# A change to a kernel

A Trainium2 kernel in Tile for eight cores. Each change is traced through the code before it is run; then its result is given, and at the end why.

## The inputs

From the reference program:

~~~python
D_MODEL = 2048
BATCH = 1
SEQ = 512
DEPTH = 1
N_META = 16
CONV_K = 4
GDN_HEADS = 8
GDN_DK = 128
GDN_DV = 128
GDN_CHUNK = 64
GLA_HEADS = 4
GLA_DK = 128
GLA_DV = 256
GLA_CHUNK = 16
GLA_GATE_RANK = 16
GLA_GATE_NORMALIZER = 16.0
GDN_QK = GDN_HEADS * GDN_DK
GDN_V = GDN_HEADS * GDN_DV
GLA_QK = GLA_HEADS * GLA_DK
GLA_V = GLA_HEADS * GLA_DV
MIX_WIDTH = GDN_V + GLA_V
D_FF = -(-8 * D_MODEL // (3 * 256)) * 256
IN_SPLITS = (2 * GDN_QK + GDN_V, GDN_V, GDN_HEADS, GDN_HEADS, GLA_QK, GLA_QK, GLA_V, GLA_V, GLA_GATE_RANK)
D_IN = sum(IN_SPLITS)
IN_OFFSETS = tuple(int(i) for i in np.cumsum(IN_SPLITS)[:-1])
NORM_EPS = 1e-6
kernel_name = "hybrid_gdn_gla_meta_block"
_first_inputs = setup_float32
_narrow_inputs = setup_float32
~~~

The reference program's inputs, by name, type and shape, before any split over the cores:

~~~text
x: bfloat16 [1, 512, 2048]
meta_tokens: bfloat16 [16, 2048]
attn_norm_w: bfloat16 [1, 2048]
w_in: bfloat16 [1, 2048, 7200]
gdn_conv_w: bfloat16 [1, 4, 3072]
gdn_a_log: bfloat16 [1, 8]
gdn_dt_bias: bfloat16 [1, 8]
gdn_norm_w: bfloat16 [1, 128]
gla_gate_w2: bfloat16 [1, 16, 512]
gla_gate_b: bfloat16 [1, 512]
gla_norm_w: bfloat16 [1, 256]
w_out: bfloat16 [1, 2048, 2048]
ffn_norm_w: bfloat16 [1, 2048]
w_gate: bfloat16 [1, 2048, 5632]
w_up: bfloat16 [1, 2048, 5632]
w_down: bfloat16 [1, 5632, 2048]
final_norm_w: bfloat16 [2048]
~~~

## The kernel

This version passes the check below. Parts that the changes do not touch are left out, as marked.

~~~python
from concourse import mybir
import concourse.bass as bass
F32, BF, U16 = mybir.dt.float32, mybir.dt.bfloat16, mybir.dt.uint16
ALU = mybir.AluOpType
AF = mybir.ActivationFunctionType
ALL = ("core_a", "core_b", "hbm")
QUAD = ("core_a", "core_b")
GROUPS = [list(range(8))]
def input_shard_spec():
    return {
        "gdn_a_log": (None, ALL),
        "gdn_dt_bias": (None, ALL),
        "gla_gate_w2": (None, None, QUAD),
        "gla_gate_b": (None, QUAD),
        "ffn_norm_w": (None, ALL),
        "final_norm_w": (ALL,),
# ... lines 17 to 23 stand in the diff
    V, A, P, T = nc.vector, nc.scalar, nc.gpsimd, nc.tensor
    EPS = 1e-6
    pid = nc.partition_id()
    lh = pid // 2
    hf = pid % 2
    HALF = [(0, 272), (272, 256)]
    CH = [[0, 1, 2], [3, 4]]
    import contextlib
# ... lines 32 to 48 stand in the diff
        def pj(shape, dt=F32):
            return pt(shape, "pj", dt)
        def pl(shape, dt=F32):
            return pt(shape, "pl", dt)
        act = A.activation
        def rsqrt(dst, src, scale, ln, post=None):
            act(ln, src, AF.Ln, scale=scale, bias=eps_t[0 : src.shape[0]])
            if post is None:
                act(dst, ln, AF.Exp, scale=-0.5)
            else:
                act(dst, ln, AF.Exp, scale=-0.5, bias=post)
        def sigmoid(x, n):
            c = tmp([128, n], BF, "sc")
            V.tensor_scalar_max(c[:], x, -40.0)
            e = tmp([128, n], F32, "se")
            act(e[:], c[:], AF.Exp, scale=-1.0)
            act(e[:], e[:], AF.Ln, bias=1.0)
# ... lines 66 to 73 stand in the diff
        w2 = sb([17, 128], BF, "w2")
        w_s = sb([128, 16, 32], BF, "w_s")
        xin = ins["x"][0].rearrange("(t p) d -> p t d", p=128)
        w_in = ins["w_in"][0].rearrange("(k p) c -> p k c", p=128)
        S = nc.sync
# ... lines 79 to 85 stand in the diff
        A.dma_start(out=rows[12:13], in_=ins["gdn_norm_w"][:, :])
        A.dma_start(out=rows[13:14], in_=ins["gla_norm_w"][:, bass.ds(hf * 128, 128)])
        A.dma_start(out=rows[14:16], in_=ins["ffn_norm_w"][0].rearrange("(k p) -> k p", p=128))
        def load_w(name, off, width=128):
            t = sb([128, 16, width], BF, name)
            S.dma_start(out=t[:], in_=w_in[:, :, off])
            return t
        w_k = load_w("w_k", bass.ds(pid * 128 + 1024, 128))
        w_q = load_w("w_q", bass.ds(pid * 128, 128))
        w_v = load_w("w_v", bass.ds(pid * 128 + 2048, 128))
        S.dma_start(out=w_s[:, :, 0:16], in_=w_in[:, :, 7184:7200])
        S.dma_start(out=w_s[:, :, 16:32], in_=w_in[:, :, 4096:4112])
        S.dma_start(out=sc2[:, 0:1], in_=ins["gdn_a_log"][0:1, 0:1].broadcast_to([128, 1]))
        S.dma_start(out=sc2[:, 1:2], in_=ins["gdn_dt_bias"][0:1, 0:1].broadcast_to([128, 1]))
        S.dma_start(out=x_sb[2][:], in_=xin[:, 2])
        S.dma_start(out=x_sb[3][:], in_=xin[:, 3])
        w_z = load_w("w_z", bass.ds(pid * 128 + 3072, 128))
        S.dma_start(out=w2[0:16], in_=ins["gla_gate_w2"][0])
        S.dma_start(out=w2[16:17], in_=ins["gla_gate_b"][:, :])
        w_gk = load_w("w_gk", bass.ds(lh * 128 + 4624, 128))
        w_gq = load_w("w_gq", bass.ds(lh * 128 + 4112, 128))
        w_gv = sb([128, 16, 2, 128], BF, "w_gv")
        S.dma_start(out=w_gv[:, :, 0], in_=w_in[:, :, bass.ds(pid * 128 + 5136, 128)])
        S.dma_start(out=w_gv[:, :, 1], in_=w_in[:, :, bass.ds(lh * 256 + (1 - hf) * 128 + 5136, 128)])
        w_gr = load_w("w_gr", bass.ds(pid * 128 + 6160, 128))
        x_own = sb([128, 4, 256], BF, "x_own")
        S.dma_start(out=x_own[:], in_=xin[:, :, bass.ds(pid * 256, 256)])
        fw = sb([128, 256], BF, "fw")
        S.dma_start(out=fw[:], in_=ins["final_norm_w"][:].unsqueeze(0).broadcast_to([128, 256]))
# ... lines 115 to 198 stand in the diff
        V.tensor_copy(vecA[:], pr[:])
        vec = sb([128, 16], F32, "vec")
        diag = sb([128, 12, 128], BF, "diag")
        def row_consts():
            pr = pl([128, 16], BF)
            T.transpose(pr[:], rows[:], ident[0:16, 0:16])
            V.tensor_copy(vec[:], pr[:])
            for i in range(12):
                V.tensor_scalar_mul(diag[:, i], ident[:], vec[:, i : i + 1])
        nea = sb([128, 1], F32, "nea")
# ... lines 209 to 218 stand in the diff
            else:
                junk = sb([128, 2048], BF, f"junkv{t}", "G2_1")
# ... lines 221 to 256 stand in the diff
        gq = sb([128, 528], BF, "gq")
        gk = sb([128, 528], BF, "gk")
        zs = sb([128, 512], BF, "zs")
        rs_ = sb([128, 512], BF, "rs_")
        s32 = sb([32, 640], F32, "s32")
        P.memset(s32[:], 0.0)
        lrT = sb([17, 640], BF, "lrT")
        P.memset(lrT[:], 1.0)
        v_gla = sb([128, 6, 256], BF, "v_gla")
# ... lines 266 to 268 left out
        for t in (qT, kT, vT):
            P.memset(t[:, 16:128], 0.0)
        MAINC = [(16, 256), (272, 256)]
        def proj(w, c0, n):
            p = pj([128, n])
            for kt in range(16):
                T.matmul(p[:], lhsT=w[:, kt], rhs=xT[:, kt, c0 : c0 + n], start=(kt == 0), stop=(kt == 15))
# ... lines 276 to 280 left out
        def proj_small(h):
            c0, n = HALF[h]
            p = pj([32, n])
            for kt in range(16):
                T.matmul(p[:], lhsT=w_s[:, kt], rhs=xT[:, kt, c0 : c0 + n], start=(kt == 0), stop=(kt == 15))
            for (a, b), dst in padded(s32, h):
                V.tensor_mul(dst, p[:, a:b], rb[0:32, c0 + a : c0 + b])
            for (_, src), (_, dst) in zip(padded(s32, h), padded(lrT, h)):
                V.tensor_copy(dst[0:16], src[0:16])
        silu = {}
        def proj_conv(i, h):
            c0, n = HALF[h]
            w = (w_q, w_k, w_v)[i]
            p = proj(w, c0, n)
            V.tensor_mul(raw[i][:, 3 + c0 : 3 + c0 + n], p[:], rb[:, c0 : c0 + n])
            pc = pl([128, n])
            for k in range(4):
                T.matmul(pc[:], lhsT=diag[:, 4 * i + k], rhs=raw[i][:, c0 + k : c0 + k + n], start=(k == 0), stop=(k == 3))
            sg = sigmoid(pc[:], n)
            if i == 2:
                for (a, b), dst in padded(vT, h):
                    V.tensor_mul(dst, sg[:, a:b], pc[:, a:b])
            else:
                s = tmp([128, n], BF, f"silu{i}{h}")
                V.tensor_mul(s[:], sg[:], pc[:])
                silu[i, h] = s
        def l2norm(i, h):
            c0, n = HALF[h]
            dstt = (qT, kT)[i]
            s = silu[i, h]
            sq = tmp([128, n], BF, "l2sq")
            V.tensor_mul(sq[:], s[:], s[:])
            pn = pl([128, n])
            T.matmul(pn[:], lhsT=ones_b[:], rhs=sq[:], start=True, stop=True)
            ln = tmp([128, n], F32, "l2ln")
            ex = tmp([128, n], BF, "l2ex")
            rsqrt(ex[:], pn[:], 1.0, ln[:], lq_t[:] if i == 0 else None)
            for (a, b), dst in padded(dstt, h):
                V.tensor_mul(dst, s[:, a:b], ex[:, a:b])
        def proj_gqk(h):
            c0, n = HALF[h]
            m0, mn = MAINC[h]
            p = proj(w_gk, c0, n)
            V.tensor_mul(gk[:, c0 : c0 + n], p[:], rb[:, c0 : c0 + n])
            p = proj(w_gq, m0, mn)
            V.scalar_tensor_tensor(out=gq[:, m0 : m0 + mn], in0=p[:], scalar=128.0**-0.5, in1=rb[:, m0 : m0 + mn], op0=ALU.mult, op1=ALU.mult)
        def proj_gv(h):
            for c in CH[h]:
                m = 16 if c == 0 else 128
                cs = 0 if c == 0 else 16 + 128 * (c - 1)
# ... lines 331 to 337 stand in the diff
            x = tmp([128, mn], BF, "xr")
            V.tensor_mul(x[:], p[:], rb[:, m0 : m0 + mn])
            sg = sigmoid(x[:], mn)
            V.scalar_tensor_tensor(out=dst[:, 256 * h : 256 * h + 256], in0=sg[:], scalar=vec[:, col : col + 1], in1=x[:], op0=ALU.mult, op1=ALU.mult)
# ... lines 342 to 347 left out
        mx = [sb([128, 2, 256], BF, f"mx{h}") for h in range(2)]
        def c3(t, n):
            return t.unsqueeze(1).broadcast_to([128, n, 128])
        st = [None, None]
        def gdn_intra(h):
            def at(shape, dt=F32):
                return pt(shape, f"g{h}", dt)
            def tm(shape, dt, tag):
                return tmp(shape, dt, tag + str(h))
            chs = CH[h]
            n = len(chs)
            main = [i for i, c in enumerate(chs) if c > 0]
            pab = at([128, n, 32])
            for i, c in enumerate(chs):
                T.transpose(pab[:, i], s32[:, 128 * c : 128 * c + 128], ident_f[0:32, 0:32])
            sm = tm([128, 8, n], F32, "sm")
            y, m_, sp, g, beta, nbeta = (sm[:, j] for j in range(6))
            vm = vmask[:, 0:n] if h == 0 else vmask[:, 1:3]
            ab = tm([128, n, 2], F32, "absel")
# ... lines 367 to 370 left out
            act(sp, m_, AF.Exp)
            act(sp, sp, AF.Ln, bias=1.0)
            V.scalar_tensor_tensor(out=sp, in0=y, scalar=0.0, in1=sp, op0=ALU.max, op1=ALU.add)
            V.scalar_tensor_tensor(out=g, in0=sp, scalar=nea[:], in1=vm, op0=ALU.mult, op1=ALU.mult)
            act(beta, ab[:, :, 1], AF.Exp, scale=-1.0)
            V.tensor_scalar_add(beta, beta, 1.0)
# ... lines 377 to 404 stand in the diff
            cs = 128 * chs[0]
            V.tensor_mul(qd[:].rearrange("p a b -> p (a b)"), qT[:, cs : cs + 128 * n], eg[:].rearrange("p a b -> p (a b)"))
            pk = at([128, n, 128], BF)
            for i, c in enumerate(chs):
                T.transpose(pk[:, i], kT[:, 128 * c : 128 * c + 128], ident[:])
            kbg, kd, vb = (tm([128, n, 128], BF, nm) for nm in ("kbg", "kd", "vb"))
            for i in range(n):
                act(kbg[:, i], pk[:, i], AF.Copy, scale=beg[:, i : i + 1])
            V.tensor_mul(kd[:], pk[:], ec[:, 1].unsqueeze(2).broadcast_to([128, n, 128]))
            pv = at([128, n, 128], BF)
            for i, c in enumerate(chs):
                T.transpose(pv[:, i], vT[:, 128 * c : 128 * c + 128], ident[:])
            for i in range(n):
                act(vb[:, i], pv[:, i], AF.Copy, scale=beta[:, i : i + 1])
            pkk = at([128, n, 128])
            for i, c in enumerate(chs):
# ... lines 421 to 428 left out
            QKT = tm([128, n, 128], BF, "QKT")
# ... lines 430 to 464 left out
            for s_ in (8, 16, 32, 64):
# ... lines 466 to 473 left out
                TT = tm([128, n, 128], BF, "TTm")
# ... lines 475 to 479 left out
        def gdn_scan(h):
            def at(shape, dt=F32):
                return pt(shape, f"g{h}", dt)
            chs = CH[h]
            TT, vb, nw, qd, QKT, kd, ec = st[h]
            po = at([128, 256])
            mi = 0
            for i, c in enumerate(chs):
                pu = at([128, 128])
                T.matmul(pu[:], lhsT=TT[:, i], rhs=vb[:, i], start=True, stop=False)
                T.matmul(pu[:], lhsT=nw[:, i], rhs=S_b[:], start=False, stop=True)
                vn = tmp([128, 128], BF, f"vn{h}")
                V.tensor_copy(vn[:], pu[:])
                if c > 0:
                    T.matmul(po[:, 128 * mi : 128 * mi + 128], lhsT=S_b[:], rhs=qd[:, i], start=True, stop=False)
                    T.matmul(po[:, 128 * mi : 128 * mi + 128], lhsT=vn[:], rhs=QKT[:, i], start=False, stop=True)
                    mi += 1
                pS = at([128, 128])
                T.matmul(pS[:], lhsT=kd[:, i], rhs=vn[:], start=True, stop=True)
                V.scalar_tensor_tensor(out=S_b[:], in0=S_f[:], scalar=ec[:, 2, i : i + 1], in1=pS[:], op0=ALU.mult, op1=ALU.add)
                V.scalar_tensor_tensor(out=S_f[:], in0=S_f[:], scalar=ec[:, 2, i : i + 1], in1=pS[:], op0=ALU.mult, op1=ALU.add)
            o_norm([po[:]], 128.0, zs[:, 256 * h : 256 * h + 256], mx[h][:, 0], at)
        def o_norm(parts, width, gate, dst, at):
            pn = at([128, 256])
            for j, p in enumerate(parts):
                sq = tmp([128, 256], BF, "osq")
                act(sq[:], p, AF.Square)
                T.matmul(pn[:], lhsT=ones_b[:], rhs=sq[:], start=(j == 0), stop=(j == len(parts) - 1))
            ln = tmp([128, 256], F32, "oln")
            rr = tmp([128, 256], BF, "orr")
            rsqrt(rr[:], pn[:], 1.0 / width, ln[:])
            t = tmp([128, 256], BF, "ot")
            V.tensor_mul(t[:], rr[:], gate)
# ... lines 513 to 519 stand in the diff
            nch = len(chs)
            py = at([128, nch, 128])
            for i, c in enumerate(chs):
                T.matmul(py[:, i], lhsT=lrT[:, 128 * c : 128 * c + 128], rhs=w2[:], start=True, stop=True)
            ab = tmp([128, nch, 128], F32, "gab")
            ng = tmp([128, nch, 128], F32, "gng")
            V.tensor_scalar_min(ng[:], py[:], 0.0)
            V.scalar_tensor_tensor(out=ab[:], in0=ng[:], scalar=2.0, in1=py[:], op0=ALU.mult, op1=ALU.subtract)
            act(ab[:], ab[:], AF.Exp)
            act(ab[:], ab[:], AF.Ln, bias=1.0)
            V.tensor_sub(la_t[:, chs[0] : chs[0] + nch], ng[:], ab[:])
            if h == 0:
                pe = at([128, 16])
                T.matmul(pe[:], lhsT=la_t[0:16, 0], rhs=Mc[0:16, 8, 0:16], start=True, stop=True)
                E = tmp([128, 16], F32, "Em")
                act(E[:], pe[:], AF.Exp, scale=1.0 / 16)
                km = tmp([128, 16], BF, "km")
                V.tensor_mul(km[:], E[:], gk[:, 0:16])
                pk = at([16, 128], BF)
                T.transpose(pk[:], km[:], ident[:])
                kmt = tmp([16, 128], BF, "kmt")
                A.copy(kmt[:], pk[:])
                p = at([128, 256])
                T.matmul(p[:], lhsT=kmt[:], rhs=v_gla[0:16, 0], start=True, stop=True)
                V.tensor_copy(SG_f[:], p[:])
                A.copy(SG_b[:], p[:])
            mains = [c for c in chs if c > 0]
            q, k = gq[:, m0 : m0 + 256], gk[:, m0 : m0 + 256]
            q2, k2 = (t.rearrange("p (c t) -> p c t", c=2) for t in (q, k))
            def expo(l0, nl):
                p = at([128, nl, 2, 128])
                for i, c in enumerate(mains):
                    T.matmul(p[:, :, i], lhsT=la_t[:, c], rhs=Mc[:, l0 : l0 + nl], start=True, stop=True)
                return p
            pe = expo(7, 2)
            E2 = tmp([128, 2, 2, 128], BF, "gE2")
# ... lines 556 to 569 stand in the diff
                T.matmul(p[:, i], lhsT=k2[:, i], rhs=q2[:, i], start=True, stop=True)
# ... lines 571 to 579 stand in the diff
                        return t.rearrange("p c (b t h) -> p (c b) t h", t=2, h=hh)
# ... lines 581 to 590 stand in the diff
                for d in range(2):
                    o = pod[:, d, 128 * i : 128 * i + 128]
                    T.matmul(o, lhsT=SG_b[:, 128 * d : 128 * d + 128], rhs=qg[:, i], start=True, stop=False)
                    T.matmul(o, lhsT=v_gla[:, c, 128 * d : 128 * d + 128], rhs=sc[:, i], start=False, stop=True)
                p = at([128, 256])
                T.matmul(p[:], lhsT=kdt[:, i], rhs=v_gla[:, c], start=True, stop=True)
                V.scalar_tensor_tensor(out=SG_b[:], in0=SG_f[:], scalar=eg[:, i : i + 1], in1=p[:], op0=ALU.mult, op1=ALU.add)
                V.scalar_tensor_tensor(out=SG_f[:], in0=SG_f[:], scalar=eg[:, i : i + 1], in1=p[:], op0=ALU.mult, op1=ALU.add)
            o_norm(po, 256.0, rs_[:, 256 * h : 256 * h + 256], mx[h][:, 1], at)
        def exchange(dst, src, stream, **kw):
            with tc.collective(replica_groups=GROUPS, shared_outs=[dst], sems=1, stream=stream) as cc:
                (recv,) = cc.sems
                inc = cc.remote_dma_broadcast_einops(dst, src, remote_sem=recv, **kw)
                cc.wait_inc(recv, inc, acquire=[dst])
        def allgather(dst, src, stream):
            exchange(dst, src, stream, repeat="R p f -> S p R f")
        def alltoall(dst, src, stream):
            exchange(dst, src, stream, rearrange="R p S f -> S p R f")
        xoT = sb([128, 2, 512], BF, "xoT", "xm")
        def own_x():
            for j in range(2):
                p = pj([128, 512], BF)
                for t in range(4):
                    T.transpose(p[:, 128 * t : 128 * t + 128], x_own[:, t, 128 * j : 128 * j + 128], ident[:])
                V.tensor_copy(xoT[:, j], p[:])
        def split2(dst, n, s):
            m = s.shape[1]
            V.tensor_copy(dst[:, n : n + m], s)
# ... lines 619 to 697 stand in the diff
            allgather(G3[c], pay2[c][:], f"fin{c}")
            V.tensor_reduce(out=s[:], in_=G3[c][:, :, 256:258], axis=mybir.AxisListType.XY, op=ALU.add)
            rsqrt(r[:], s[:], 1.0 / 2048, ln[:])
# ... lines 701 to 742 stand in the diff
        rb2a = sb([128, 2, 256], F32, "rb2a", "rb")
# ... lines 744 to 749 stand in the diff
        outproj(1)
# ... lines 751 to 764 stand in the diff
~~~

## The check

Each version is built for the chip and then run in the instruction-level simulator with its race detector on. The run must end, and the outputs must be finite and agree with the reference within bounds. A version can fail by a data race, a semaphore race, a deadlock, NaN or inf, wrong values, a read of memory that it has not written, or a refusal by the build. The simulator fills memory that was never written with NaN and refuses most reads of bytes that still belong to an earlier tile. Tile gives a tile its slot at its first write; tiles of one tag take their slots in the order in which the code first writes them, while other ready work may be reordered; a deadlock over slots is found when the kernel is built.

## Change 1, to the kernel above

~~~diff
--- before.py
+++ after.py
@@ -17,7 +17,7 @@
         "w_out": (None, None, ALL),
         "w_gate": (None, None, ALL),
         "w_up": (None, None, ALL),
-        "w_down": (None, ALL, None),
+        "w_down": (None, None, ALL),
     }
 def kernel(tc, ins, outs):
     nc = tc.nc
@@ -32,17 +32,23 @@
     es = contextlib.ExitStack()
     with es:
         cst = es.enter_context(tc.sbuf_pool(name="cst", bufs=1))
-        wk = es.enter_context(tc.sbuf_pool(name="wk", bufs=2))
+        cm = es.enter_context(tc.sbuf_pool(name="cm", bufs=2))
         ps = es.enter_context(tc.psum_pool(name="ps", bufs=1))
+        wks = contextlib.ExitStack()
+        es.enter_context(wks)
+        wk = wks.enter_context(tc.sbuf_pool(name="wk", bufs=1))
         def sb(shape, dt, name, tag=None):
             return cst.tile(shape, dt, name=name, tag=tag or name)
-        TWO = set("gX osq xr sc se ss vn0 vn1 Tm0 TTm0 Tm1 TTm1 ft1 ft2".split())
-        ALIAS = {"hf": "oln", "l2ln": "gab", "hsq": "osq", "l2sq": "ss", "l2ex": "ss"}
+        TWO = set("gX osq vn0 vn1 Tm0 TTm0 Tm1 TTm1".split())
+        CM = set("xr sc se ss ft1 ft2".split())
+        ALIAS = {"l2ln": "gab", "gE2": "gng", "l2sq": "ss", "l2ex": "ss"}
         for h_ in "01":
             for a, b in dict(X2="eg", X2T="N", X="P1", XT="P1T", P2="D", P2T="DT", Y="D", nw="P4").items():
                 ALIAS[a + h_] = b + h_
         def tmp(shape, dt, tag, bufs=None):
             tg = ALIAS.get(tag, tag)
+            if tg in CM:
+                return cm.tile(shape, dt, name=tag, tag=tg, bufs=2)
             return wk.tile(shape, dt, name=tag, tag=tg, bufs=bufs or (2 if tg in TWO else 1))
         def pt(shape, tag, dt=F32):
             return ps.tile(shape, dt, name=tag, tag=tag, bufs=2)
@@ -66,8 +72,10 @@
             s = tmp([128, n], BF, "ss")
             act(s[:], e[:], AF.Exp, scale=-1.0)
             return s
-        x_sb = [sb([128, 2048], BF, f"xs{t}") for t in range(4)]
-        xm = sb([16, 2048], BF, "xm")
+        x_all = sb([128, 16 * 640], BF, "x_all", "xs")
+        x_sb = [x_all[:, 2048 * t : 2048 * t + 2048] for t in range(4)]
+        xm = sb([128, 2048], BF, "xm")
+        nc.vector.memset(xm[:], 0.0)
         rows = sb([16, 128], BF, "rows")
         rowsA = sb([16, 128], BF, "rowsA")
         sc2 = sb([128, 2], BF, "sc2")
@@ -79,7 +87,7 @@
         A.preload_act_table_set("natural_log_exp_and_others")
         S.dma_start(out=rowsA[:], in_=ins["attn_norm_w"][0].rearrange("(k p) -> k p", p=128))
         S.dma_start(out=x_sb[0][:], in_=xin[:, 0])
-        S.dma_start(out=xm[:], in_=ins["meta_tokens"][:, :])
+        S.dma_start(out=xm[112:128], in_=ins["meta_tokens"][:, :])
         S.dma_start(out=x_sb[1][:], in_=xin[:, 1])
         for i in range(3):
             A.dma_start(out=rows[4 * i : 4 + 4 * i], in_=ins["gdn_conv_w"][0, :, bass.ds(pid * 128 + 1024 * i, 128)])
@@ -115,84 +123,87 @@
         w_o = sb([128, 16, 256], BF, "w_o")
         S.dma_start(out=w_o[:], in_=ins["w_out"][0].rearrange("(k p) c -> p k c", p=128))
         w_g = [sb([128, 4, 640], BF, f"w_g{k}") for k in range(4)]
-        w_u = []
         gsrc = ins["w_gate"][0].rearrange("(k p) c -> p k c", p=128)
         usrc = ins["w_up"][0].rearrange("(k p) c -> p k c", p=128)
         w_d = []
         def load_gate_up():
+            t = sb([128, 16, 640], BF, "w_u", "xs")
             for k in range(4):
                 S.dma_start(out=w_g[k][:], in_=gsrc[:, 4 * k : 4 * k + 4, 0:640])
-            for k in range(4):
-                t = sb([128, 4, 640], BF, f"w_u{k}", f"xs{k}")
-                S.dma_start(out=t[:], in_=usrc[:, 4 * k : 4 * k + 4, 0:640])
-                w_u.append(t)
+                S.dma_start(out=t[:, 4 * k : 4 * k + 4], in_=usrc[:, 4 * k : 4 * k + 4, 0:640])
+            return t
         def load_wgu():
             t = sb([128, 16, 2, 64], BF, "w_gu", "junk")
             S.dma_start(out=t[:, :, 0], in_=gsrc[:, :, 640:704])
             S.dma_start(out=t[:, :, 1], in_=usrc[:, :, 640:704])
             return t
         def load_wd():
+            src = ins["w_down"][0].rearrange("(r q) c -> q r c", r=8)
             for k in range(6):
-                t = sb([128, 2048], BF, f"w_d{k}", ("w_q", "w_k", "w_v", "w_gq", "w_gk", "w_z")[k])
+                t = sb([128, 8, 256], BF, f"w_d{k}", ("w_q", "w_k", "w_v", "w_z", "w_gk", "w_gq")[k])
                 kp = 128 if k < 5 else 64
-                S.dma_start(out=t[0:kp], in_=ins["w_down"][0, 128 * k : 128 * k + kp])
+                if k == 5:
+                    V.memset(t[64:128], 0.0)
+                S.dma_start(out=t[0:kp], in_=src[128 * k : 128 * k + kp])
                 w_d.append(t)
         ones_f = sb([128, 128], F32, "ones_f")
         P.memset(ones_f[:], 1.0)
         ident_f = sb([128, 128], F32, "ident_f")
-        U_f = sb([128, 128], F32, "U_f")
-        SL_f = sb([128, 128], F32, "SL_f")
         def sel(out, in_, op, base, cm, pattern):
             P.affine_select(out=out, in_=in_, pattern=pattern, compare_op=op, fill=0.0, base=base, channel_multiplier=cm)
         sel(ident_f[:], ones_f[:], ALU.is_equal, 0, 1, [[-1, 128]])
         ident = sb([128, 128], BF, "ident")
         V.tensor_copy(ident[:], ident_f[:])
-        sel(U_f[:], ones_f[:], ALU.is_ge, 0, -1, [[1, 128]])
-        sel(SL_f[:], ones_f[:], ALU.is_gt, 0, 1, [[-1, 128]])
         ones_b = sb([128, 128], BF, "ones_b")
         V.memset(ones_b[:], 1.0)
         U_b = sb([128, 128], BF, "U_b")
         SL_b = sb([128, 128], BF, "SL_b")
         SU_b = sb([128, 128], BF, "SU_b")
-        V.tensor_copy(U_b[:], U_f[:])
-        V.tensor_copy(SL_b[:], SL_f[:])
-        V.tensor_sub(SU_b[:], U_b[:], ident[:])
+        Mc = sb([128, 9, 128], BF, "Mc")
+        vmask = sb([128, 3], F32, "vmask")
+        LEV = (64, 32, 16, 8, 4, 2, 1)
         bd = {1: ident, 128: ones_b}
-        for s_ in (2, 4, 8, 16, 32, 64):
-            t = sb([128, 128], BF, f"bd{s_}")
-            v = t[:].rearrange("p (b s) -> p b s", s=s_)
-            o = ones_b[:].rearrange("p (b s) -> p b s", s=s_)
-            nb = 128 // s_
-            sel(v, o, ALU.is_ge, 0, 1, [[-s_, nb], [0, s_]])
-            sel(v, v, ALU.is_ge, s_ - 1, -1, [[s_, nb], [0, s_]])
-            bd[s_] = t
         ML, MU = {}, {}
-        for h in (1, 2, 4, 8, 16, 32, 64):
-            d = sb([128, 128], BF, f"dd{h}", "ddt" if h < 8 else None)
-            V.tensor_sub(d[:], bd[2 * h][:], bd[h][:])
-            u = sb([128, 128], BF, f"mu{h}")
-            V.tensor_mul(u[:], d[:], SU_b[:])
-            MU[h] = u
-            ML[h] = d
-        LEV = (64, 32, 16, 8, 4, 2, 1)
-        Mc = sb([128, 9, 128], BF, "Mc")
-        for l, h in enumerate(LEV):
-            mv = Mc[:, l].rearrange("p (b t h) -> p b t h", t=2, h=h)
-            sl = SL_b[:].rearrange("p (b t h) -> p b t h", t=2, h=h)
-            ub = U_b[:].rearrange("p (b t h) -> p b t h", t=2, h=h)
-            bh = bd[h][:].rearrange("p (b t h) -> p b t h", t=2, h=h)
-            for t, src in ((0, sl), (1, ub)):
-                (V if l % 2 else P).tensor_mul(mv[:, :, t], src[:, :, t], bh[:, :, t])
-        P.tensor_copy(Mc[:, 7], U_b[:])
-        P.tensor_copy(Mc[:, 8], SL_b[:])
-        vmask = sb([128, 3], F32, "vmask")
-        P.memset(vmask[:], 1.0)
-        sel(vmask[:, 0:1], vmask[:, 0:1], ALU.is_gt, 16, -1, [[0, 1]])
+        def late_consts():
+            sel(U_b[:], ones_b[:], ALU.is_ge, 0, -1, [[1, 128]])
+            sel(SL_b[:], ones_b[:], ALU.is_gt, 0, 1, [[-1, 128]])
+            P.tensor_sub(SU_b[:], U_b[:], ident[:])
+            for s_ in (2, 4, 8, 16, 32, 64):
+                t = sb([128, 128], BF, f"bd{s_}")
+                v = t[:].rearrange("p (b s) -> p b s", s=s_)
+                o = ones_b[:].rearrange("p (b s) -> p b s", s=s_)
+                nb = 128 // s_
+                sel(v, o, ALU.is_ge, 0, 1, [[-s_, nb], [0, s_]])
+                sel(v, v, ALU.is_ge, s_ - 1, -1, [[s_, nb], [0, s_]])
+                bd[s_] = t
+            for h in (1, 2, 4, 8, 16, 32, 64):
+                d = sb([128, 128], BF, f"dd{h}", "ddt" if h < 8 else None)
+                P.tensor_sub(d[:], bd[2 * h][:], bd[h][:])
+                u = sb([128, 128], BF, f"mu{h}")
+                P.tensor_mul(u[:], d[:], SU_b[:])
+                MU[h] = u
+                ML[h] = d
+            for l, h in enumerate(LEV):
+                mv = Mc[:, l].rearrange("p (b t h) -> p b t h", t=2, h=h)
+                sl = SL_b[:].rearrange("p (b t h) -> p b t h", t=2, h=h)
+                ub = U_b[:].rearrange("p (b t h) -> p b t h", t=2, h=h)
+                bh = bd[h][:].rearrange("p (b t h) -> p b t h", t=2, h=h)
+                for t, src in ((0, sl), (1, ub)):
+                    P.tensor_mul(mv[:, :, t], src[:, :, t], bh[:, :, t])
+            P.tensor_copy(Mc[:, 7], U_b[:])
+            P.tensor_copy(Mc[:, 8], SL_b[:])
+            P.memset(vmask[:], 1.0)
+            sel(vmask[:, 0:1], vmask[:, 0:1], ALU.is_gt, 16, -1, [[0, 1]])
         eps_t = sb([128, 1], F32, "eps_t")
         V.memset(eps_t[:], EPS)
         lq_t = sb([128, 1], F32, "lq_t")
         import math
         V.memset(lq_t[:], -0.5 * math.log(128.0))
+        wz = sb([128, 512], BF, "wz", "raw0")
+        V.memset(wz[:], 0.0)
+        pw_ = ps.tile([128, 512], F32, name="warm", tag="g1", bufs=2)
+        for _ in range(20):
+            T.matmul(pw_[:], lhsT=wz[:, 0:128], rhs=wz[:], start=True, stop=True)
         pr = pl([128, 16], BF)
         T.transpose(pr[:], rowsA[:], ident[0:16, 0:16])
         vecA = sb([128, 16], F32, "vecA")
@@ -209,10 +220,12 @@
         dtb = sb([128, 1], F32, "dtb")
         ssq = sb([128, 5], F32, "ssq")
         rst = sb([128, 5], F32, "rst")
+        rst0 = sb([16, 1], F32, "rst0")
         rb = sb([128, 528], F32, "rb")
         V.memset(ssq[:], 1.0)
         def stats(t):
-            src, n = (xm, 16) if t == 0 else (x_sb[t - 1], 128)
+            src = xm if t == 0 else x_sb[t - 1]
+            n = 128
             if t in (0, 1, 3):
                 junk = sb([128, 2048], BF, "junk")
                 act(junk[0:n], src[:], AF.Square, accum_out=ssq[0:n, t : t + 1])
@@ -221,36 +234,48 @@
                 V.scalar_tensor_tensor(out=junk[0:n], in0=src[:], scalar=1.0, in1=src[:], op0=ALU.mult, op1=ALU.mult, accum_out=ssq[0:n, t : t + 1])
         xT = sb([128, 16, 528], BF, "xT")
         lns = sb([128, 8], F32, "lns")
-        def bcast_cols(dst, cols, widths, ptile):
-            p = ptile([128, sum(widths)])
+        def hilo(src, nm):
+            n = src.shape[1]
+            t = cst.tile([128, 2, n], BF, name=nm, tag=nm)
+            V.tensor_copy(t[:, 0], src)
+            V.tensor_sub(t[:, 1], src, t[:, 0])
+            return t
+        def bcast_cols(dst, src, sels, ptile, nm):
+            hl = hilo(src, nm)
+            p = ptile([128, sum(x.shape[1] for x in sels)])
             o = 0
-            for c, n in zip(cols, widths):
-                T.matmul(p[:, o : o + n], lhsT=c.broadcast_to([n, 128]), rhs=ident_f[0:n, 0:n], start=True, stop=True)
+            for c, x in enumerate(sels):
+                n = x.shape[1]
+                for t in range(2):
+                    T.matmul(p[:, o : o + n], lhsT=hl[:, t, c : c + 1].broadcast_to([128, 128]), rhs=x, start=(t == 0), stop=(t == 1))
                 o += n
             A.copy(dst, p[:])
+            return hl
         def prep(h):
             c0, n = HALF[h]
             for kt in range(16):
-                p = (pj, pl)[kt % 2]([128, n], BF)
-                o = 0
-                if h == 0:
-                    T.transpose(p[:, 0:16], xm[:, kt * 128 : kt * 128 + 128], ident[0:16, 0:16])
-                    o = 16
-                for t in range(2):
-                    T.transpose(p[:, o + 128 * t : o + 128 + 128 * t], x_sb[2 * h + t][:, kt * 128 : kt * 128 + 128], ident[:])
+                p = (pj, pl)[kt % 2]([128, 384], BF)
+                blocks = [xm, x_sb[0], x_sb[1]] if h == 0 else [x_sb[2], x_sb[3]]
+                for t, b in enumerate(blocks):
+                    T.transpose(p[:, 128 * t : 128 * t + 128], b[:, kt * 128 : kt * 128 + 128], ident[:])
+                o = 112 if h == 0 else 0
                 if kt % 2:
-                    act(xT[:, kt, c0 : c0 + n], p[:], AF.Copy, scale=vecA[:, kt : kt + 1])
+                    act(xT[:, kt, c0 : c0 + n], p[:, o : o + n], AF.Copy, scale=vecA[:, kt : kt + 1])
                 else:
-                    V.tensor_scalar_mul(xT[:, kt, c0 : c0 + n], p[:], vecA[:, kt : kt + 1])
+                    V.tensor_scalar_mul(xT[:, kt, c0 : c0 + n], p[:, o : o + n], vecA[:, kt : kt + 1])
             cs = CH[h]
             for t in cs:
                 stats(t)
             a, b = cs[0], cs[-1] + 1
             rsqrt(rst[:, a:b], ssq[:, a:b], 1.0 / 2048, lns[:, a:b])
             if h == 0:
-                bcast_cols(rb[:, 0:272], [rst[0:16, 0:1], rst[:, 1:2], rst[:, 2:3]], [16, 128, 128], pl)
+                hl = bcast_cols(rb[:, 0:272], rst[:, 0:3], [ident[:, 112:128], ident[:], ident[:]], pl, "rhl0")
+                p = pl([16, 1])
+                for t in range(2):
+                    T.matmul(p[:], lhsT=ident[:, 112:128], rhs=hl[:, t, 0:1], start=(t == 0), stop=(t == 1))
+                V.tensor_copy(rst0[:], p[:])
             else:
-                bcast_cols(rb[:, 272:528], [rst[:, 3:4], rst[:, 4:5]], [128, 128], pl)
+                bcast_cols(rb[:, 272:528], rst[:, 3:5], [ident[:], ident[:]], pl, "rhl1")
         raw = [sb([128, 531], BF, f"raw{i}") for i in range(3)]
         for r_ in raw:
             V.memset(r_[:, 0:3], 0.0)
@@ -331,7 +356,7 @@
                 p = pj([m, 256])
                 for kt in range(16):
                     T.matmul(p[:], lhsT=xT[:, kt, cs : cs + m], rhs=w_gv[:, kt].rearrange("p a c -> p (a c)"), start=(kt == 0), stop=(kt == 15))
-                act(v_gla[0:m, c], p[:], AF.Copy, scale=rst[0:m, c : c + 1])
+                act(v_gla[0:m, c], p[:], AF.Copy, scale=rst0[:] if c == 0 else rst[:, c : c + 1])
         def proj_gate(w, dst, col, h):
             m0, mn = MAINC[h]
             p = proj(w, m0, mn)
@@ -377,28 +402,38 @@
             V.reciprocal(beta, beta)
             V.tensor_mul(beta, beta, vm)
             V.tensor_scalar_mul(nbeta, beta, -1.0)
-            Gu = tm([128, n, 128], F32, "Gu")
+            ghl = tm([128, 2, n], BF, "ghl")
+            glo = tm([128, n], F32, "glo")
+            V.tensor_copy(ghl[:, 0], g)
+            V.tensor_sub(glo[:], g, ghl[:, 0])
+            V.tensor_copy(ghl[:, 1], glo[:])
+            Gu = tm([128, 2, n, 128], BF, "Gu")
             for i in range(n):
-                V.tensor_scalar_mul(Gu[:, i], U_f[:], g[:, i : i + 1])
+                V.tensor_scalar_mul(Gu[:, 0, i], U_b[:], g[:, i : i + 1])
+                V.tensor_scalar_mul(Gu[:, 1, i], U_b[:], glo[:, i : i + 1])
             pD, pDT = at([128, n, 128]), at([128, n, 128])
+            def gsum(out, lhsT):
+                for t in range(2):
+                    T.matmul(out.rearrange("p a b -> p (a b)"), lhsT=lhsT, rhs=Gu[:, t].rearrange("p a b -> p (a b)"), start=(t == 0), stop=(t == 1))
             for i in range(n):
-                T.matmul(pD[:, i], lhsT=Gu[:, i], rhs=SL_f[:], start=True, stop=True)
-            T.matmul(pDT[:].rearrange("p a b -> p (a b)"), lhsT=SL_f[:], rhs=Gu[:].rearrange("p a b -> p (a b)"), start=True, stop=True)
+                for t in range(2):
+                    T.matmul(pD[:, i], lhsT=Gu[:, t, i], rhs=SL_b[:], start=(t == 0), stop=(t == 1))
+            gsum(pDT[:], SL_b[:])
             D, DT = tm([128, n, 128], BF, "D"), tm([128, n, 128], BF, "DT")
             act(D[:], pD[:], AF.Exp)
             act(DT[:], pDT[:], AF.Exp)
             V.tensor_mul(D[:], D[:], c3(SL_b[:], n))
             V.tensor_mul(DT[:], DT[:], c3(U_b[:], n))
             pc = at([128, 3, n])
-            T.matmul(pc[:, 0], lhsT=U_f[:], rhs=g, start=True, stop=True)
-            T.matmul(pc[:, 1], lhsT=SL_f[:], rhs=g, start=True, stop=True)
-            T.matmul(pc[:, 2], lhsT=ones_f[:], rhs=g, start=True, stop=True)
+            for j, m in enumerate((U_b, SL_b, ones_b)):
+                for t in range(2):
+                    T.matmul(pc[:, j], lhsT=m[:], rhs=ghl[:, t], start=(t == 0), stop=(t == 1))
             ec = tm([128, 3, n], F32, "ec")
             act(ec[:], pc[:], AF.Exp)
             beg = tm([128, n], F32, "beg")
             V.tensor_mul(beg[:], beta, ec[:, 0])
             pg = at([128, n, 128])
-            T.matmul(pg[:].rearrange("p a b -> p (a b)"), lhsT=ones_f[:], rhs=Gu[:].rearrange("p a b -> p (a b)"), start=True, stop=True)
+            gsum(pg[:], ones_b[:])
             eg = tm([128, n, 128], BF, "eg")
             act(eg[:], pg[:], AF.Exp)
             qd = tm([128, n, 128], BF, "qd")
@@ -513,7 +548,8 @@
             V.tensor_mul(dst, parts[0], t[:])
         la_t = sb([128, 5, 128], BF, "la_t")
         def gla(h):
-            at = pl
+            def at(shape, dt=F32):
+                return pt(shape, f"g{1 - h}", dt)
             c0, n = HALF[h]
             m0, mn = MAINC[h]
             chs = CH[h]
@@ -556,14 +592,16 @@
             act(E2[:], pe[:], AF.Exp, scale=1.0 / 16)
             eg = tmp([128, 2], F32, "geg")
             act(eg[:], pe[:, 0, :, 127], AF.Exp, scale=1.0 / 16)
+            Xs = []
+            for l0 in (0, 2, 4, 6):
+                nl = min(2, 7 - l0)
+                pe = expo(l0, nl)
+                X = tmp([128, 2, 2, 128], BF, "gX", 4)
+                act(X[:, 0:nl], pe[:], AF.Exp, scale=1.0 / 16)
+                Xs.append(X)
             qg, kd = tmp([128, 2, 128], BF, "gqg"), tmp([128, 2, 128], BF, "gkd")
+            V.tensor_mul(kd[:], E2[:, 1], k2)
             V.tensor_mul(qg[:], E2[:, 0], q2)
-            V.tensor_mul(kd[:], E2[:, 1], k2)
-            pk = at([128, 2, 128], BF)
-            for i in range(2):
-                T.transpose(pk[:, i], kd[:, i], ident[:])
-            kdt = tmp([128, 2, 128], BF, "gkdt")
-            A.copy(kdt[:], pk[:])
             sc = tmp([128, 2, 128], BF, "gsc")
             p = at([128, 2, 128])
             for i in range(2):
@@ -571,9 +609,8 @@
             V.tensor_mul(sc[:], p[:], c3(ident[:], 2))
             for l0 in (0, 2, 4, 6):
                 nl = min(2, 7 - l0)
-                pe = expo(l0, nl)
-                X = tmp([128, 2, 2, 128], BF, "gX")
-                act(X[:, 0:nl], pe[:], AF.Exp, scale=1.0 / 16)
+                X = Xs[l0 // 2]
+                p = at([128, nl, 2, 128])
                 for j in range(nl):
                     hh = LEV[l0 + j]
                     def vv(t):
@@ -581,10 +618,15 @@
                     x = X[:, j]
                     V.tensor_mul(vv(x)[:, :, 0], vv(x)[:, :, 0], vv(k2)[:, :, 0])
                     V.tensor_mul(vv(x)[:, :, 1], vv(x)[:, :, 1], vv(q2)[:, :, 1])
-                    p = at([128, 2, 128])
                     for i in range(2):
-                        T.matmul(p[:, i], lhsT=x[:, i], rhs=x[:, i], start=True, stop=True)
-                    V.copy_predicated(sc[:], MU[hh][:].bitcast(U16).unsqueeze(1).broadcast_to([128, 2, 128]), p[:])
+                        T.matmul(p[:, j, i], lhsT=x[:, i], rhs=x[:, i], start=True, stop=True)
+                for j in range(nl):
+                    V.copy_predicated(sc[:], MU[LEV[l0 + j]][:].bitcast(U16).unsqueeze(1).broadcast_to([128, 2, 128]), p[:, j])
+            pk = at([128, 2, 128], BF)
+            for i in range(2):
+                T.transpose(pk[:, i], kd[:, i], ident[:])
+            kdt = tmp([128, 2, 128], BF, "gkdt")
+            A.copy(kdt[:], pk[:])
             pod = at([128, 2, 256])
             po = [pod[:, 0], pod[:, 1]]
             for i, c in enumerate(mains):
@@ -619,79 +661,70 @@
             V.tensor_sub(dst[:, n + m : n + 2 * m], s, dst[:, n : n + m])
         def outproj(h):
             g = G1[h].rearrange("p r (t n) -> p r t n", t=2)
+            hft = sb([128, 2, 256], F32, f"hft{h}", "s32")
+            hsq = sb([128, 2, 256], BF, f"hsq{h}", "lrT")
             sqs = []
             for j in range(2):
                 p = pj([128, 256])
                 for t in range(2):
                     for r in range(8):
                         T.matmul(p[:], lhsT=w_o[:, 8 * t + r, 128 * j : 128 * j + 128], rhs=g[:, r, t], start=(t == 0 and r == 0), stop=(t == 1 and r == 7))
-                hf_ = tmp([128, 256], F32, "hf")
-                V.tensor_add(hf_[:], p[:], xoT[:, j, 256 * h : 256 * h + 256])
-                sq = tmp([128, 256], BF, "hsq")
-                act(sq[:], hf_[:], AF.Square)
+                hf_ = hft[:, j]
+                V.tensor_add(hf_, p[:], xoT[:, j, 256 * h : 256 * h + 256])
+                sq = hsq[:, j]
+                act(sq, hf_, AF.Square)
                 sqs.append(sq)
-                V.tensor_scalar_mul(pay[h][:, 256 * j : 256 * j + 256], hf_[:], vec[:, 14 + j : 15 + j])
-                A.copy(hb[h][:, j], hf_[:])
-            pq = pt([128, 2], f"g{h}")
+                V.tensor_scalar_mul(pay[h][:, 256 * j : 256 * j + 256], hf_, vec[:, 14 + j : 15 + j])
+                A.copy(hb[h][:, j], hf_)
+            pq = pj([128, 2])
             for i in range(2):
                 for j in range(2):
                     T.matmul(pq[:, i : i + 1], lhsT=sqs[j][:, 128 * i : 128 * i + 128], rhs=ones_b[:, 0:1], start=(j == 0), stop=(j == 1))
             split2(pay[h], 512, pq[:])
         def ffn_norm(h):
-            s, r, ln = (tmp([128, 2], F32, f"{nm}{h}") for nm in ("fss", "frs", "fln"))
+            s, r, ln = (sb([128, 2], F32, f"{nm}{h}") for nm in ("fss", "frs", "fln"))
             V.tensor_reduce(out=s[:], in_=G2[h][:, :, 512:516].rearrange("p r (a c) -> p c r a", a=2), axis=mybir.AxisListType.XY, op=ALU.add)
             rsqrt(r[:], s[:], 1.0 / 2048, ln[:])
-            bcast_cols(rb2[h], [r[:, 0:1], r[:, 1:2]], [128, 128], lambda sh: pt(sh, f"g{h}"))
+            bcast_cols(rb2[h], r[:], [ident[:], ident[:]], pj, f"fhl{h}")
         def gateup(h):
             g = G2[h]
             def pf(shape):
-                return pt(shape, f"g{h}")
+                return pt(shape, ("pl", "g0")[h])
             def mm(p, w):
                 for kt in range(16):
                     T.matmul(p, lhsT=w(kt), rhs=g[:, kt // 2, 256 * (kt % 2) : 256 * (kt % 2) + 256], start=(kt == 0), stop=(kt == 15))
-            for ct in range(6):
+            V.memset(actt[h][64:128, 0], 0.0)
+            for j, ct in enumerate((5, 0, 1, 2, 3, 4)):
                 t1, t2 = tmp([128, 256], BF, "ft1"), tmp([128, 256], BF, "ft2")
                 pg_ = pf([128, 256])
                 if ct < 5:
                     mm(pg_[:], lambda kt: w_g[kt // 4][:, kt % 4, 128 * ct : 128 * ct + 128])
                     V.tensor_mul(t1[:], pg_[:], rb2[h])
                     pu_ = pf([128, 256])
-                    mm(pu_[:], lambda kt: w_u[kt // 4][:, kt % 4, 128 * ct : 128 * ct + 128])
+                    mm(pu_[:], lambda kt: w_u[:, kt, 128 * ct : 128 * ct + 128])
                     s1 = sigmoid(t1[:], 256)
                     V.tensor_mul(s1[:], s1[:], t1[:])
                     V.tensor_mul(t2[:], pu_[:], rb2[h])
-                    V.tensor_mul(actt[h][:, ct], s1[:], t2[:])
+                    V.tensor_mul(actt[h][:, j], s1[:], t2[:])
                 else:
                     mm(pg_[:], lambda kt: w_gu[:, kt].rearrange("p a c -> p (a c)"))
                     V.tensor_mul(t1[:], pg_[:], rb2[h])
                     s1 = sigmoid(t1[:], 256)
                     V.tensor_mul(s1[0:64], s1[0:64], t1[0:64])
-                    V.tensor_mul(actt[h][0:64, 5], s1[0:64], t1[64:128])
+                    V.tensor_mul(actt[h][0:64, j], s1[0:64], t1[64:128])
+                if j % 3 == 2:
+                    a = j // 3
+                    allgather(GA[h][a][:].rearrange("p r j n -> p r (j n)"), actt[h][:, 3 * a : 3 * a + 3].rearrange("p j n -> p (j n)"), f"act{h}{a}")
         def down(c):
             h, i = c // 2, c % 2
-            for s_ in range(8):
-                p = (pj, pl)[h]([128, 2, 128])
-                for q in range(2):
-                    ct = 2 * s_ + q
-                    for k in range(6):
-                        kp = 128 if k < 5 else 64
-                        T.matmul(p[:, q], lhsT=w_d[k][0:kp, 128 * ct : 128 * ct + 128], rhs=actt[h][0:kp, k, 128 * i : 128 * i + 128], start=(k == 0), stop=(k == 5))
-                if s_ % 2:
-                    V.tensor_copy(sendd[c][:, s_], p[:].rearrange("p a b -> p (a b)"))
-                else:
-                    A.copy(sendd[c][:, s_], p[:].rearrange("p a b -> p (a b)"))
-            alltoall(recvd[c], sendd[c][:], f"a2a{c}")
-        def final(c):
-            h, i = c // 2, c % 2
-            ss, s, r, ln = (tmp([128, 1], F32, f"{nm}{c}") for nm in ("zss", "zs2", "zr2", "zln"))
-            p = pt([128, 256], f"g{h}")
-            rv = recvd[c].rearrange("p r (q t) -> p r q t", q=2)
+            p = pt([128, 256], "pj")
             for q in range(2):
-                o = p[:, 128 * q : 128 * q + 128]
-                T.matmul(o, lhsT=hb[h][:, q, 128 * i : 128 * i + 128], rhs=ident[:], start=True, stop=False)
-                for r_ in range(8):
-                    T.matmul(o, lhsT=rv[:, r_, q], rhs=ident[:], start=False, stop=(r_ == 7))
-            jk = tmp([128, 256], BF, "osq")
+                T.matmul(p[:, 128 * q : 128 * q + 128], lhsT=hb[h][:, q, 128 * i : 128 * i + 128], rhs=ident[:], start=True, stop=False)
+            for j, k in enumerate((5, 0, 1, 2, 3, 4)):
+                for r in range(8):
+                    T.matmul(p[:], lhsT=GA[h][j // 3][:, r, j % 3, 128 * i : 128 * i + 128], rhs=w_d[k][:, r], start=False, stop=(j == 5 and r == 7))
+            ss, s, r, ln = (sb([128, 1], F32, f"{nm}{c}") for nm in ("zss", "zs2", "zr2", "zln"))
+            jk = sb([128, 256], BF, f"zjk{c}", "zs")
             act(jk[:], p[:], AF.Square, accum_out=ss[:])
             V.tensor_mul(pay2[c][:, 0:256], p[:], fw[:])
             split2(pay2[c], 256, ss[:])
@@ -701,42 +734,43 @@
             o = zo[h][:, i]
             V.tensor_scalar_mul(o, G3[c][:, :, 0:256], r[:])
             S.dma_start(out=outs[0][0, 128 * c : 128 * c + 128], in_=o.rearrange("p r f -> p (r f)"))
+        prep(0)
+        row_consts()
+        late_consts()
+        for i in (1, 0, 2):
+            proj_conv(i, 0)
+        proj_small(0)
         V.tensor_copy(dtb[:], sc2[:, 1:2])
         act(nea[:], sc2[:, 0:1], AF.Exp)
         V.tensor_scalar_mul(nea[:], nea[:], -1.0)
-        prep(0)
-        row_consts()
-        for i in (1, 0, 2):
-            proj_conv(i, 0)
-        proj_small(0)
         l2norm(1, 0)
         l2norm(0, 0)
         gdn_intra(0)
+        proj_gate(w_z, zs, 12, 0)
+        proj_gqk(0)
+        proj_gv(0)
+        proj_gate(w_gr, rs_, 13, 0)
+        gla(0)
+        gdn_scan(0)
+        G1 = [sb([128, 8, 512], BF, f"G1_{h}", ("G2_1", "xT")[h])[:] for h in range(2)]
+        allgather(G1[0], mx[0][:].rearrange("p a b -> p (a b)"), "g1a")
         prep(1)
         for i in (1, 0, 2):
             proj_conv(i, 1)
         proj_small(1)
         l2norm(1, 1)
         l2norm(0, 1)
-        proj_gate(w_z, zs, 12, 0)
-        gdn_scan(0)
         gdn_intra(1)
-        proj_gqk(0)
-        proj_gv(0)
-        proj_gate(w_gr, rs_, 13, 0)
-        gla(0)
-        G1 = [sb([128, 8, 512], BF, f"G1_{h}", ("G2_1", "xT")[h])[:] for h in range(2)]
-        allgather(G1[0], mx[0][:].rearrange("p a b -> p (a b)"), "g1a")
-        load_gate_up()
+        w_u = load_gate_up()
         w_gu = load_wgu()
+        own_x()
         proj_gate(w_z, zs, 12, 1)
-        gdn_scan(1)
         proj_gqk(1)
         proj_gv(1)
         proj_gate(w_gr, rs_, 13, 1)
-        own_x()
         load_wd()
         gla(1)
+        gdn_scan(1)
         allgather(G1[1], mx[1][:].rearrange("p a b -> p (a b)"), "g1b")
         pay = [sb([128, 516], BF, f"pay{h}", f"raw{h}") for h in range(2)]
         hb = [sb([128, 2, 256], BF, f"hb{h}", ("raw2", "qT")[h]) for h in range(2)]
@@ -744,6 +778,9 @@
         rb2 = [rb2a[:, 0], rb2a[:, 1]]
         actt = [sb([128, 6, 256], BF, f"act{h}", ("diag", "v_gla")[h]) for h in range(2)]
         G2 = [sb([128, 8, 516], BF, f"G2_{h}", ("w_gv", "G2_1")[h])[:] for h in range(2)]
+        wks.close()
+        lt = es.enter_context(tc.sbuf_pool(name="lt", bufs=1))
+        GA = [[lt.tile([128, 8, 3, 256], BF, name=f"GA0{a}", tag=f"GA0{a}") for a in range(2)], []]
         outproj(0)
         allgather(G2[0], pay[0][:], "g2a")
         ffn_norm(0)
@@ -751,14 +788,10 @@
         allgather(G2[1], pay[1][:], "g2b")
         ffn_norm(1)
         gateup(0)
+        GA[1] = [sb([128, 8, 3, 256], BF, f"GA1{a}", ("xT", "xs")[a]) for a in range(2)]
         gateup(1)
-        sendd = [sb([128, 8, 256], BF, f"sd{c}", ("w_gr", "xm")[c % 2]) for c in range(4)]
-        rd = [sb([128, 2, 8, 256], BF, f"rd{h}", ("w_gv", "w_o")[h]) for h in range(2)]
-        recvd = [rd[c // 2][:, c % 2] for c in range(4)]
         pay2 = [sb([128, 258], BF, f"py2{c}", ("kT", "vT", "gq", "gk")[c]) for c in range(4)]
-        G3a = sb([128, 4, 8, 258], BF, "G3a", "xT")
-        G3 = [G3a[:, c] for c in range(4)]
+        G3 = [sb([128, 8, 258], BF, f"G3_{c}", f"w_g{c}")[:] for c in range(4)]
         zo = [sb([128, 2, 8, 256], BF, f"zout{h}", "G2_1") for h in range(2)]
         for c in range(4):
             down(c)
-            final(c)
~~~

### Trace

1. Hunks in order.
- `w_down` shard spec moves to the last axis.
- Pools: `cm` (bufs 2) and a closable `wk` (bufs 1); new alias table.
- `x_all` under tag `xs` replaces four `xs{t}` tiles; `xm` becomes [128, 2048], zeroed, with its DMA to partitions 112:128.
- `load_gate_up` returns one `w_u` under `xs`; `load_wd` changes tags and shape.
- `late_consts` moves the masks to `P`; fp32 masks go; a warm-up runs on PSUM tag `g1`.
- `hilo`/`bcast_cols` use bf16 pairs; `rst0` is added; `prep` transposes full blocks.
- `gdn_intra` splits g into hi/lo; `gla` uses tags `g{1-h}`, with four `gX` slots.
- `outproj`, `ffn_norm`, `gateup` get new tags and gathers of `actt`; `down` takes over `final`.
- Call order: the first half, including `gla(0)`, `gdn_scan(0)` and gather `G1[0]`, now precedes `prep(1)`.
- The tail closes `wk`, opens `lt`, and adds `GA` and four `G3` tiles.

2. `xm`: are partitions 0:112 written before the transposes? `nc.vector.memset(xm[:], 0.0)` covers all 128, then the DMA overwrites 112:128. For h = 0 a block is 384 columns, bf16, 768 bytes, inside one bank. The slice starts at `o = 112`: columns 112:128 are meta, 128:384 are x, 272 in all, equal to `n`. For h = 1, o = 0 and n = 256. The indices agree.

3. `rst` for chunk 0 now sits on partitions 112..127. `bcast_cols` selects it with `ident[:, 112:128]`, and `rst0` is made by the same selector as a [16, 1] product. Other rows of column 0 come from zeros: ssq 0, and rsqrt of eps is finite, so the zero weights yield no NaN. `ones_f` is still used only for `ident_f`.

4. Tag `xs`: `x_all` has 10240 bf16 = 20480 bytes; `w_u` is 16·640, the same; `GA11` is 8·3·256 = 6144 elements. `x_all` is last read in `prep(1)`, which precedes `load_gate_up` in code. `GA11` is first written in `gateup(1)`, after `gateup(0)`; the other reads of `w_u` are also in `gateup(1)`. With a = 1 its gather needs j = 5 (ct = 4), after the last `w_u` read. That order closes. `GA10` on `xT` follows `G1_1`, whose reads end in `outproj(1)`.

5. Tag `G2_1` in `cst`, bufs=1. Who shares it? `junk = sb([128, 2048], BF, f"junkv{t}", "G2_1")` for t not in (0, 1, 3), that is t = 2 and t = 4; `G1_0` by `("G2_1", "xT")[h]`; later `G2_1` and `zo`. In the old order both `prep` calls came before `G1`. The new first writes run:
 - `prep(0)`: stats(0), stats(1) use `junk`; stats(2) writes `junkv2`.
 - `allgather(G1[0], ...)` writes `G1_0`.
 - `prep(1)`: CH[1] = [3, 4]; stats(3) uses `junk`, stats(4) writes `junkv4`.
So `junkv4` needs the slot while `G1_0` owns it.

6. When is `G1_0` released? Its reader is `outproj(0)`: `rhs=g[:, r, t]` with g from `G1[0]`. That call stands after `prep(1)`, all `proj_conv(i, 1)`, `gla(1)` and `gdn_scan(1)`. Can its matmuls run early, so that the slot frees before stats(4)?
 - Each accumulates into `p = pj([128, 256])`, tag `pj`, two slots, first written in code order.
 - Earlier `pj` tiles include `proj_conv(1, 1)` and `proj_conv(0, 1)`, each read by `V.tensor_mul(raw[i]..., p[:], rb[:, c0 : c0 + n])` with c0 = 272.
 - `rb[:, 272:528]` is written by `bcast_cols(..., rst[:, 3:5], ...)`, after `rsqrt(rst[:, a:b], ssq[:, a:b], ...)` with a = 3, b = 5.
 - `ssq[:, 4]` is the `accum_out` of stats(4), the instruction that writes `junkv4`.

7. The cycle: stats(4) waits for the slot of `G1_0`; that waits for `outproj(0)`'s matmuls; they wait for `pj` slots held by half-1 projections; those wait for `rb`; that waits for stats(4). With two `pj` slots, the first two half-1 projections hold both. Could reordering escape? First writes within `pj` keep code order, so `outproj(0)` cannot overtake. Could `junkv4` be written before `G1_0`? Tiles of `G2_1` also keep code order. Nothing opens the ring.

8. Remaining places. `down`: `p[:, 0:128]` is opened with `start=True, stop=False`, then `p[:, 128:256]` with `start=True`. Both lie in one 2 KiB bank; the Trainium skill's PSUM page says the first matmul of a group clears the written-bits of the whole bank over its quadrants, not the data. The following `start=False` matmuls over `p[:]` then overwrite columns 0:128, where the bits are clear, and add on 128:256. The residual `hb` for q = 0 is lost in every c: finite wrong values on a chip.

9. `load_wd`: `w_d5` goes on `w_gq`, last read by `proj_gqk(1)`, before the call; rows 64:128 are zeroed, as is `actt[h][64:128, 0]` for j = 0. `gla` on `g1`/`g0`: `expo` with nl = 2 fills 2·2·128·4 = 2048 bytes, one bank, and each is freed by its `act`. `hft{h}` takes 2048 bytes in the `s32` slot of 2560. These hold. The SBUF total cannot be formed, since lines are left out.

10. Weighing: the slot cycle on `G2_1` is certain on every schedule and is found when the kernel is built, ahead of any simulated value. The cleared bits in `down` would matter only later. A space refusal cannot be excluded but no printed line shows one. The forecast is a deadlock, reported by the build around `junkv4` and `G1_0`.

Verdict before the run: it deadlocks (chance of passing: 3 in 100).

### Result

The version deadlocked.

~~~text
concourse.bass_interp.DeadlockException: Deadlock detected!
Tile G1_1_1174 (needed by I-1934, InstRemoteDMABroadcastHostgenTriggerAnt from kernel.py::643) is waiting for a slot of tag 'xT' of pool 'cst' (bufs=1); all of that tag's slots are held by xT_220.
Tile act0_1943 (needed by I-2095, InstMemset from kernel.py::696) is waiting for a slot of tag 'diag' of pool 'cst' (bufs=1); all of that tag's slots are held by diag_212.
Tile junkv4_1246 (needed by I-1247, InstTensorScalarPtr from kernel.py::234) is waiting for a slot of tag 'G2_1' of pool 'cst' (bufs=1); all of that tag's slots are held by G1_0_1173.
Tile w_d5_1775 (needed by I-1776, InstMemset from kernel.py::146) is waiting for a slot of tag 'w_gq' of pool 'cst' (bufs=1); all of that tag's slots are held by w_gq_150.
Tile G2_0_1945 (needed by I-2005, InstRemoteDMABroadcastHostgenTriggerAnt from kernel.py::643) is waiting for a slot of tag 'w_gv' of pool 'cst' (bufs=1); all of that tag's slots are held by w_gv_152.
Tile act1_1944 (needed by I-2372, InstMemset from kernel.py::696) is waiting for a slot of tag 'v_gla' of pool 'cst' (bufs=1); all of that tag's slots are held by v_gla_236.
Tile w_u_1615 (needed by I-1617, InstDMACopy from kernel.py::133) is waiting for a slot of tag 'xs' of pool 'cst' (bufs=1); all of that tag's slots are held by x_all_113.
Tile w_d2_1769 (needed by I-1770, InstDMACopy from kernel.py::147) is waiting for a slot of tag 'w_v' of pool 'cst' (bufs=1); all of that tag's slots are held by w_v_136.
Tile w_d3_1771 (needed by I-1772, InstDMACopy from kernel.py::147) is waiting for a slot of tag 'w_z' of pool 'cst' (bufs=1); all of that tag's slots are held by w_z_144.
Tile w_d4_1773 (needed by I-1774, InstDMACopy from kernel.py::147) is waiting for a slot of tag 'w_gk' of pool 'cst' (bufs=1); all of that tag's slots are held by w_gk_148.
[cut]
~~~

## Trying a fix

Steps 5 to 7 found it: `junkv4_1246` waits for tag `G2_1`, held by `G1_0_1173`; the message is cut. `stats(4)` needs another slot: `junk` is free after `stats(3)` and large enough. Step 8's cleared residual in `down` is mended too, by opening with a full-width matmul.

~~~diff
--- before.py
+++ after.py
@@ -231,5 +231,5 @@
                 act(junk[0:n], src[:], AF.Square, accum_out=ssq[0:n, t : t + 1])
             else:
-                junk = sb([128, 2048], BF, f"junkv{t}", "G2_1")
+                junk = sb([128, 2048], BF, f"junkv{t}", "G2_1" if t == 2 else "junk")
                 V.scalar_tensor_tensor(out=junk[0:n], in0=src[:], scalar=1.0, in1=src[:], op0=ALU.mult, op1=ALU.mult, accum_out=ssq[0:n, t : t + 1])
         xT = sb([128, 16, 528], BF, "xT")
@@ -719,9 +719,10 @@
             h, i = c // 2, c % 2
             p = pt([128, 256], "pj")
-            for q in range(2):
-                T.matmul(p[:, 128 * q : 128 * q + 128], lhsT=hb[h][:, q, 128 * i : 128 * i + 128], rhs=ident[:], start=True, stop=False)
             for j, k in enumerate((5, 0, 1, 2, 3, 4)):
                 for r in range(8):
-                    T.matmul(p[:], lhsT=GA[h][j // 3][:, r, j % 3, 128 * i : 128 * i + 128], rhs=w_d[k][:, r], start=False, stop=(j == 5 and r == 7))
+                    T.matmul(p[:], lhsT=GA[h][j // 3][:, r, j % 3, 128 * i : 128 * i + 128], rhs=w_d[k][:, r], start=(j == 0 and r == 0), stop=(j == 5 and r == 7))
+                    if j == 0 and r == 0:
+                        for q in range(2):
+                            T.matmul(p[:, 128 * q : 128 * q + 128], lhsT=hb[h][:, q, 128 * i : 128 * i + 128], rhs=ident[:], start=False, stop=False)
             ss, s, r, ln = (sb([128, 1], F32, f"{nm}{c}") for nm in ("zss", "zs2", "zr2", "zln"))
             jk = sb([128, 256], BF, f"zjk{c}", "zs")
~~~

`junk` now serves stats 0, 1, 3 and 4 and then `w_gu`, each released by its own instruction or last reader, at 4096 bytes every time, so no ring is left and no space is added. In `down` one `start=True` covers all 256 columns, and the residual adds to them. The main risk is a second fault behind the deadlock, in a left-out line or the SBUF total; otherwise a pass is expected. Chance of passing: 75 in 100.

The patched version passed the check.

The run confirms that moving `junkv4` to `junk` opens the ring; the patched version was not run on a chip. It cures the fault and keeps the new order. It gives up an overlap: `stats(4)` on the Vector engine now waits for the scratch of `stats(3)` on the Scalar engine. By the same rule, gathering `G1[0]` after `prep(1)` would also open the ring, but `G1_0` would then wait for `stats(4)`; no run tried it. No run tested the `down` hunk alone, so its need rests on the written-bits rule of step 8, not on a run.

## Why change 1 failed

The deciding rule is slot ownership in a pool with bufs=1: a tile gets its slot at its first write, same-tag first writes keep code order, and the slot is freed only after the tile's last use. The scratch line itself is older than the change. Before it, both `prep` calls preceded the first gather, so both scratch tiles had finished with the slot by then.

On a chip. The build stops while the instructions are being ordered, so no program exists and nothing reaches a chip.

The trace in hindsight. The forecast was right. Steps 5 to 7 decided it. The message confirms the tag clash; its printed part does not show the `pj` link, which rests on the printed code. Step 8's second fault, cleared bits in `down`, was not run by itself. Its reading agrees with the zero-region rule of the Trainium skill's PSUM page, and the patched version does not have it. Step 9's doubt about space rested on left-out lines. The first result does not report a space refusal, and the patched version built with one tile moved to the equally large `junk` slot.

To carry over. When calls are reordered in a Tile kernel, list for each one-slot tag its tiles in the new first-write order, and check that no use of a tile depends, through slots of any tag or through data, on the tile that comes next.
